# A change to a kernel

A Trainium2 kernel in raw Bass. Each change is traced through the code before it is run; then its result is given, and at the end why.

## The inputs

From the reference program:

~~~python
D_MODEL = 1024
BATCH = 1
SEQ = 512
DEPTH = 2
N_META = 16
EPS = 1e-6
A_HEADS = 4
A_WIDTH = D_MODEL
A_HEAD_DIM = A_WIDTH // A_HEADS
A_CHUNK = 64
B_WIDTH = D_MODEL
B_BLOCKS = 8
B_BLOCK_DIM = B_WIDTH // B_BLOCKS
B_CONV = 4
LRU_C = 8.0
C_HEADS = D_MODEL // 128
C_QK_DIM = D_MODEL // (2 * C_HEADS)
C_V_DIM = 2 * C_QK_DIM
ROT_DIM = C_QK_DIM // 4
ROPE_THETA = 500000.0
Q_BLOCK = 128
D_FF = 4 * D_MODEL
N_AB = (DEPTH + 1) // 2
N_C = DEPTH // 2
AB_SPLITS = [A_WIDTH, A_WIDTH, A_WIDTH, A_WIDTH, A_HEADS, A_HEADS, B_WIDTH, B_WIDTH]
AB_IN = sum(AB_SPLITS)
C_SPLITS = [C_HEADS * 2 * C_QK_DIM, C_HEADS * 2 * C_QK_DIM, C_HEADS * C_V_DIM]
C_IN = sum(C_SPLITS)
HEAD_DIM = 64
N_EVEN = (DEPTH + 1) // 2
N_ODD = DEPTH // 2
NORM_EPS = 1e-6
D_FF_2 = ((8 * D_MODEL // 3 + 255) // 256) * 256
POOL_WINDOWS = (2, 4, 8, 16)
POOL_GROUPS = len(POOL_WINDOWS)
POOL_WIDTH = D_MODEL // 4
POOL_GC = POOL_WIDTH // POOL_GROUPS
ATTN_Q_HEADS = (3 * D_MODEL // 4) // HEAD_DIM
def setup_inputs(seed=0):
    out = dict(first_inputs(seed))
    for name, value in second_inputs(seed + 1).items():
        if name != "x":
            out[name + "_2"] = value
    return out
def setup_inputs(seed=0):
    import zlib
    import numpy as np
    out = dict(_drawn_inputs(seed))
    spreads = {}
    factors = {'lru_b_r': 64.0,
     'lru_b_i': 52.262,
     'ev_sink_2': 8.0,
     'cv_dw_b_2': 6.577,
     'cv_ln_g_2': 4.577,
     'cv_ln_b_2': 26.56,
     'ssm_conv_b_2': 3.775,
     'ssm_D_2': 10.31,
     'ssm_norm_w_2': 5.222}
    for name, (base, spread) in spreads.items():
        noise = np.random.default_rng([zlib.crc32(name.encode()), seed]).standard_normal(out[name].shape)
        drawn = base * np.exp(spread * noise) if base else spread * noise
        out[name] = jnp.asarray(drawn.astype(out[name].dtype))
    for name, factor in factors.items():
        out[name] = (out[name] * factor).astype(out[name].dtype)
    return out
~~~

## The kernel

This version passes the check below. Parts that the changes do not touch are left out, as marked.

~~~python
import math
from contextlib import ExitStack
import numpy as np
import concourse.bass as bass
from concourse import mybir
P = 128
D = 1024
DT = D // P
META = 16
SEQ = 512
T1 = META + SEQ
T2 = SEQ
A_HEADS, A_DIM = 4, 256
CONV1 = 4
LRU_C = 8.0
C_HEADS, C_QK, C_V = 8, 64, 128
# ... lines 17 to 22 left out
HD = 64
# ... lines 24 to 30 left out
CHUNKS = {}
def _plan():
# ... lines 33 to 35 left out
        CHUNKS[name] = n
# ... lines 37 to 48 left out
    def ffn(i):
# ... lines 50 to 84 left out
def build(nc, xT, weights, vecs, mats, lru_w, pool_w, rope1, rope2, pool_inv, out):
    f32, f32r = mybir.dt.float32, mybir.dt.float32r
    ALU, ACT, AX = mybir.AluOpType, mybir.ActivationFunctionType, mybir.AxisListType
    tt, stt, ts = nc.vector.tensor_tensor, nc.vector.scalar_tensor_tensor, nc.vector.tensor_scalar
    mm = nc.tensor.matmul
    ctx = ExitStack()
    with ctx:
# ... lines 92 to 97 left out
        YH, YL = sb("y_hi", [P, DT, T1], f32r), sb("y_lo", [P, DT, T1], f32r)
        RAW = sb("w_raw", [P, 4, DT * P])
        WH, WL = sb("w_hi", [P, 2, DT * P], f32r), sb("w_lo", [P, 2, DT * P], f32r)
        ident = sb("ident", [P, P])
# ... lines 102 to 109 left out
        SM = sb("small", [P, 64])
        ident_b, mask_b = sb("ident_bf16", [P, P], mybir.dt.bfloat16), sb("mask_bf16", [P, P], mybir.dt.bfloat16)
        C_SUM = sb("c_sums", [P, 34])
        COL = sb("columns", [P, 144])
        RS, ACC = sb("scale", [P, T1]), sb("square_sum", [P, T1])
        AR = sb("arena", [P, 35 * T1])
        def area(at, tiles, width=T1):
            return AR[:, at * T1:at * T1 + tiles * width].rearrange("p (f t) -> p f t", t=width)
        G = ctx.enter_context(nc.psum_tensor("psum", [P, 8, 512], f32))
        GF = G[:, :, :].rearrange("p b n -> p (b n)")
        SCR = area(29, 6)
        SQ = [SCR[:, i, :] for i in range(2)]
        VAR, DEV = SCR[:, 4, 0:T2], SCR[:, 5, 0:T2]
        HSQ = [area(i, 1)[:, 0, :] for i in (26, 27, 28, 33)]
        VCOL, SCOL, RCOL = (COL[:, 8 * i:8 * i + 8] for i in range(3))
        HVAR, HDEV, HCOL = (COL[:, 24 + 40 * i:64 + 40 * i] for i in range(3))
# ... lines 126 to 141 left out
        h_ready, h_high, h_low = sem("h_ready"), sem("h_high"), sem("h_low")
        silu_done = sem("silu_done")
        ones_ready = sem("ones_ready")
        out_done = sem("out_done")
        st = {k: sem(k) for k in (
            "lru_w", "lru_sp", "lru_xc", "lru_ps", "lru_sg", "lru_ex", "lru_v", "lru_sq", "lru_h", "lru_ge",
# ... lines 148 to 154 stand in the diff
            "o_fe", "o_gp", "o_gt", "o_gu", "o_dg", "o_w", "o_m", "o_y", "o_yd", "o_z", "o_g", "o_gc", "o_mu", "o_xm", "o_sl")}
        block = ctx.enter_context(nc.Block())
        def is1(n):
            return n < CHUNKS["c_out"]
        def slots(n):
            return 2 if is1(n) else 4
# ... lines 161 to 202 left out
        def split_high(act, n, i, c):
# ... lines 204 to 206 left out
            nc.scalar.activation(WH[:, (n + c) % 2, :], RAW[:, (n + c) % 4, :], ACT.Copy).then_inc(high_ready, 1)
        def pool_stream(pool, begin, end):
            def one(n, i, c):
                pool.wait_ge(high_ready, 4 * i + n + c + 1)
                nc.gpsimd.tensor_tensor(WL[:, (n + c) % 2, :], RAW[:, (n + c) % 4, :], WH[:, (n + c) % 2, :],
                                        ALU.subtract).then_inc(low_ready, 1)
            fours(pool, end - begin, lambda i, c: one(begin, i, c))
        def product(pe, n, count, hi, lo, kt=8, start=0, follow=False, parts=None):
            w = width(n)
            if start >= count:
                return
            if not start and not follow and parts is None:
                pe.wait_ge(psum_free, n + 4)
            def step(i, c, waits=False):
                pe.wait_ge(low_ready, 4 * i + n + c + 1)
                pe.wait_ge(psum_free, 4 * i + n + c - slots(n) + 1 + 4)
                o = acc(n, c)
                banks = o.shape[1]
                ws = (n + c) % 2
                last = None
                for k in range(kt):
                    if waits:
                        pe.wait_ge(h_low, parts + k + 1)
                    for p, (wt, x) in enumerate(((WH, hi), (WH, lo), (WL, hi))):
                        for a in range(banks):
                            last = mm(o[:, a, :], wt[:, ws, k * P:k * P + P],
                                      x[:, k, a * (w // banks):(a + 1) * (w // banks)],
                                      start=(k == 0 and p == 0), stop=(k == kt - 1 and p == 2))
                last.then_inc(tile_done, 1)
            if parts is not None:
                step(0, 0, True)
                start = 1
            fours(pe, count, step, start=start)
# ... lines 240 to 260 left out
        def take_scaled_add(dve, n, count, dst, w):
            def step(i, c):
# ... lines 263 to 265 left out
                tt(toks(t, n), acc(n, c), toks(RS[:, 0:w], n), ALU.mult).then_inc(psum_free, 1)
# ... lines 267 to 269 left out
        def norm_act(act, name, srcs, w, beside=None):
            q, base, size = NORMS[name]
            for f, src in enumerate(srcs):
                if base + f >= 2:
                    act.wait_ge(sum_in, base + f - 1)
                nc.scalar.activation(SCR[:, (base + f) % 2, 0:w], src, ACT.Square).then_inc(sq_in, 1)
# ... lines 276 to 278 left out
            nc.scalar.activation(SCR[:, 5, 0:w], SCR[:, 4, 0:w], ACT.Sqrt).then_inc(std_in, 1)
# ... lines 280 to 290 left out
        def norm_dve_stats(dve, name, w, dims):
# ... lines 292 to 296 left out
            nc.vector.reciprocal(SCR[:, 4, 0:w], SCR[:, 5, 0:w])
            dve.drain()
        def split_act(act, name, his, w, start=0):
            for f, hi in enumerate(his, start):
                tmp = SCR[:, 2 + f % 2, 0:w]
                act.wait_ge(h_ready, READY_AT[name] + f + 1)
                nc.scalar.activation(hi, tmp, ACT.Copy).then_inc(h_high, 1)
        def norm_split_dve(dve, srcs, gains, his, los, w, base):
            n = len(srcs)
            def make(f):
                stt(SCR[:, 2 + f % 2, 0:w], srcs[f], gains[f], SCR[:, 4, 0:w], ALU.mult,
# ... lines 308 to 311 left out
            for f in range(n):
                dve.wait_ge(h_high, base + f + 1)
                if f < 2:
                    dve.drain()
                tt(los[f], SCR[:, 2 + f % 2, 0:w], his[f], ALU.subtract).then_inc(h_low, 1)
# ... lines 317 to 320 left out
        SPLIT_AT, READY_AT = {}, {}
        order = [("lru", 8), ("mh", 8)]
        order += [(f"mlp0_{p}", f) for p, f in enumerate(FF1_PARTS)] + [("ch", 8)]
        order += [(f"mlp1_{p}", f) for p, f in enumerate(FF1_PARTS)]
        def ffn_order(i):
            return [(f"ffn{i}_{p}", f) for p, f in enumerate(FF2_PARTS)]
        order += ffn_order(0) + [("e_pool", 2), ("e_attn", 6)] + ffn_order(1) + ffn_order(2)
        order += [("o_g", 4), ("ssm", 8)] + ffn_order(3)
        at = ready = 0
        for name, size in order:
# ... lines 331 to 337 stand in the diff
        SCALES = ["mix0", "mlp0", "mix1", "mlp1"]
        PREPS = ["mix0", "mlp0", "mix1", "mlp1", "f0", "even", "f1", "f2", "odd", "f3"]
        PREP_GAIN = {"mix0": ("norm_mix", 0), "mlp0": ("norm_mlp", 0), "mix1": ("norm_mix", 1), "mlp1": ("norm_mlp", 1),
                     "f0": ("norm_w_2", 0), "even": ("norm_w_2", 2), "f1": ("norm_w_2", 4), "f2": ("norm_w_2", 6),
                     "odd": ("norm_w_2", 8), "f3": ("norm_w_2", 10)}
        SUMS = ["mix0", "mlp0", "mix1", "mlp1", "final", "f0p", "evenp", "f1p", "f2p", "oddp", "f3p"]
        SQUARES = {}
# ... lines 345 to 347 left out
        def resid(block2):
            return [H[:, f, META:T1] if block2 else H[:, f, :] for f in range(DT)]
# ... lines 350 to 356 left out
        def square(act, name, f, src, w):
            dst = ACC if f == 0 else SQ[f % 2]
            nc.scalar.activation(dst[:, 0:w], src, ACT.Square).then_inc(squared, 1)
# ... lines 360 to 364 left out
        def parts_of(name):
            return (YH, YL) if name == "mix0" else (XH, XL)
        def high_part(act, name, f, w):
            r = resid(not wide(name))[f]
            nc.scalar.activation(parts_of(name)[0][:, f, 0:w], r, ACT.Copy, scale=prep_gain(name, f)).then_inc(x_high, 1)
        def low_part(dve, name, f, w):
# ... lines 371 to 373 left out
            stt(lo[:, f, 0:w], r, prep_gain(name, f), hi[:, f, 0:w], ALU.mult, ALU.subtract).then_inc(x_low, 1)
# ... lines 375 to 389 left out
        def root_act(act, name, w):
            act.wait_ge(mean_ready, SUMS.index(name) + 1)
            n = len(token_tiles(w))
            nc.scalar.activation(SCOL[:, 0:n], VCOL[:, 0:n], ACT.Sqrt).then_inc(dev_ready, 1)
        def root_dve(dve, name, w, scale=1.0):
# ... lines 395 to 399 left out
            nc.vector.reciprocal(RCOL[:, 0:n], SCOL[:, 0:n]).then_inc(root_ready, 1)
        def scale_act(act, name, w, func):
            act.wait_ge(spread, SUMS.index(name) + 1)
            nc.scalar.activation(RS[:, 0:w], GF[:, 3072:3072 + w], func).then_inc(scale_ready, 1)
        WIDE_SUMS = ["f0", "even", "f1", "f2", "odd", "f3"]
        def first_tiles(pe, name, n, more=None):
# ... lines 406 to 410 left out
            def passes(c, k):
                o = acc(n, c)
                parts = o.shape[1]
# ... lines 414 to 431 left out
            else:
                for k in range(DT):
# ... lines 434 to 437 left out
                    src = ACC if k == 0 else SQ[k % 2]
                    mm(G[:, 4, :], ones[:, :], src[:, 0:T2], start=(k == 0), stop=(k == DT - 1)).then_inc(wide_summed, 1)
        def first_act(act, name, n, func=ACT.Copy):
# ... lines 441 to 444 left out
            else:
                split_high(act, n + 2, 0, 0)
                act.wait_ge(wide_mean, WIDE_SUMS.index(name) + 1)
                nc.scalar.activation(DEV, VAR, ACT.Sqrt).then_inc(wide_dev, 1)
# ... lines 449 to 469 left out
        def tail_dve(dve, n, name, w, finish, low):
# ... lines 471 to 475 left out
            for f in range(DT):
# ... lines 477 to 479 left out
                dve.sem_inc(psum_free, 1)
# ... lines 481 to 502 left out
        def post_dve(dve, name, g, scale, y=None):
# ... lines 504 to 506 left out
            if name == "final":
                for f in range(DT + 2):
                    if f < DT:
                        stt(r[f], r[f], g[f], ps, ALU.mult, ALU.mult).then_inc(updated, 1)
                    if f >= 2:
                        low_part(dve, AFTER[name], f - 2, T2)
            else:
                y = YF if y is None else y
                def term(f):
                    stt(SCR[:, 2 + f % 2, 0:T2], y[:, f, 0:T2], g[f], ps, ALU.mult, ALU.mult).then_inc(term_ready, 1)
# ... lines 517 to 530 left out
        def heads_pe(pe, heads, size, base, bc, w, beside=None):
            tiles = token_tiles(w)
            nt = len(tiles)
            if beside:
                beside(0)
            for h in range(heads):
                pe.wait_ge(hn_sq, base + size * (h + 1))
                for j, (t0, _, _) in enumerate(tiles):
                    for e in range(size):
                        last = mm(G[:, 4, nt * h + j:nt * h + j + 1], HSQ[(size * h + e) % 4][:, t0:t0 + P], ones[:, 0:1],
                                  start=(e == 0), stop=(e == size - 1))
                last.then_inc(hn_sum, 1)
            if beside:
                beside(1)
            pe.wait_ge(hn_rec, 1 if base == 0 else 2)
            for h in range(heads):
                if beside and h == heads // 2:
                    beside(2)
                if h >= 2:
                    pe.wait_ge(hn_used, bc + h - 1)
                for j, (t0, t1, m) in enumerate(tiles):
                    last = mm(GF[:, HB[h % 2] + t1:HB[h % 2] + t1 + m],
                              HCOL[:, nt * h + j:nt * h + j + 1].broadcast_to([P, P]), ident[:, t1 - t0:t1 - t0 + m],
                              start=True, stop=True)
                last.then_inc(hn_bc, 1)
            if beside:
                beside(3)
        HB = (2048, 3072)
        def heads_act(act, name, src, heads, size, base, bc, hi, w, beside=None):
            cols = len(token_tiles(w)) * heads
            for i in range(heads * size):
                if i >= 4:
                    act.wait_ge(hn_sum, bc + (i - 4) // size + 1)
                nc.scalar.activation(HSQ[i % 4][:, 0:w], src[:, i, 0:w], ACT.Square).then_inc(hn_sq, 1)
            if beside:
                beside(1)
            act.wait_ge(hn_var, 1 if base == 0 else 2)
            nc.scalar.activation(HDEV[:, 0:cols], HVAR[:, 0:cols], ACT.Sqrt).then_inc(hn_dev, 1)
            if not beside:
                split_act(act, name, [hi[:, i, 0:w] for i in range(heads * size)], w)
                return
            n = heads * size
            for k in range(2):
                beside(2 + k)
                split_act(act, name, [hi[:, i, 0:w] for i in range(k * n // 2, (k + 1) * n // 2)], w, k * n // 2)
            beside(4)
        def heads_dve(dve, name, src, heads, size, dims, g, base, bc, hi, lo, w, beside=None, floor=None):
            cols = len(token_tiles(w)) * heads
            if beside:
                beside(0)
            dve.wait_ge(hn_sum, bc + heads)
            if floor is None:
                ts(HVAR[:, 0:cols], G[:, 4, 0:cols], 1.0 / dims, EPS, ALU.mult, ALU.add).then_inc(hn_var, 1)
            else:
                stt(HVAR[:, 0:cols], G[:, 4, 0:cols], 1.0 / dims, floor, ALU.mult, ALU.add).then_inc(hn_var, 1)
            dve.wait_ge(hn_dev, 1 if base == 0 else 2)
            nc.vector.reciprocal(HCOL[:, 0:cols], HDEV[:, 0:cols]).then_inc(hn_rec, 1)
            n = heads * size
            if beside:
                beside(1)
            def make(i):
                h = i // size
                if i % size == 0:
                    dve.wait_ge(hn_bc, bc + h + 1)
                last = stt(SCR[:, 2 + i % 2, 0:w], src[:, i, 0:w], g[i], GF[:, HB[h % 2]:HB[h % 2] + w],
                           ALU.mult, ALU.mult).then_inc(h_ready, 1)
            make(0)
            for i in range(n):
                dve.drain()
                half = beside and i + 1 == n // 2
                if i + 1 < n and not half:
                    make(i + 1)
                dve.wait_ge(h_high, SPLIT_AT[name][0] + i + 1)
                last = tt(lo[:, i, 0:w], SCR[:, 2 + i % 2, 0:w], hi[:, i, 0:w], ALU.subtract).then_inc(h_low, 1)
                if (i + 1) % size == 0:
                    dve.drain()
                    dve.sem_inc(hn_used, 1)
                if half:
                    beside(2)
                    make(i + 1)
            if beside:
                beside(3)
            dve.drain()
# ... lines 614 to 619 left out
        def mlp_act(act, l):
            w = width(CHUNKS[f"mlp{l}_up0"])
            first_act(act, f"mlp{l}", CHUNKS[f"mlp{l}_up0"], ACT.Square)
            for p, f in enumerate(FF1_PARTS):
                n = CHUNKS[f"mlp{l}_up{p}"]
                def hidden(i, c):
                    act.wait_ge(psum_free, 4 * i + n + c + 1 + 4)
                    nc.scalar.activation(YH[:, 4 * i + c, 0:w], SCR[:, 2 + c % 2, 0:w], ACT.Square).then_inc(h_high, 1)
# ... lines 628 to 638 left out
        def mlp_dve(dve, l):
# ... lines 640 to 642 left out
            for p, f in enumerate(FF1_PARTS):
                n, s = CHUNKS[f"mlp{l}_up{p}"], SPLIT_AT[f"mlp{l}_{p}"][0]
                def step(i, c):
# ... lines 646 to 651 left out
                    dve.wait_ge(h_high, 4 * i + s + c + 1)
                    tt(YL[:, 4 * i + c, 0:w], SCR[:, c % 2, 0:w], YH[:, 4 * i + c, 0:w], ALU.subtract).then_inc(h_low, 1)
# ... lines 654 to 670 left out
        def ffn_act(act, i):
            first_act(act, f"f{i}", CHUNKS[f"ffn{i}_up0"])
            for p, f in enumerate(FF2_PARTS):
                n = CHUNKS[f"ffn{i}_up{p}"]
                def work(j, c):
# ... lines 676 to 679 left out
                    else:
                        nc.scalar.activation(YH[:, 2 * j + c // 2, 0:T2], SCR[:, c // 2, 0:T2],
                                             ACT.Copy).then_inc(h_high, 1)
# ... lines 683 to 692 left out
        def ffn_dve(dve, i):
            first_dve(dve, f"f{i}", CHUNKS[f"ffn{i}_up0"])
            for p, f in enumerate(FF2_PARTS):
                n, (s, _) = CHUNKS[f"ffn{i}_up{p}"], SPLIT_AT[f"ffn{i}_{p}"]
                u = i * sum(FF2_PARTS) + sum(FF2_PARTS[:p])
                def step(j, c):
# ... lines 699 to 701 left out
                    if c % 2 == 0:
                        tt(SCR[:, 2 + c // 2, 0:T2], acc(n, c)[:, 0, :], RS[:, 0:T2], ALU.mult).then_inc(psum_free, 1)
# ... lines 704 to 707 left out
                    dve.wait_ge(h_high, 2 * j + s + c // 2 + 1)
                    tt(YL[:, 2 * j + c // 2, 0:T2], SCR[:, c // 2, 0:T2], YH[:, 2 * j + c // 2, 0:T2],
                       ALU.subtract).then_inc(h_low, 1)
# ... lines 711 to 748 left out
        def lru_act(act):
            nc.scalar.activation(SM[:, 8:16], V[:, VEC["lam"]:VEC["lam"] + 8], ACT.Abs)
            act.drain()
            nc.scalar.activation(SM[:, 16:24], SM[:, 8:16], ACT.Exp, scale=-1.0).then_inc(st["lru_sp"], 1)
# ... lines 753 to 759 left out
            for f in range(DT):
# ... lines 761 to 770 left out
                nc.scalar.activation(TH, RG, ACT.Tanh, scale=DECAY[:, f:f + 1]).then_inc(st["lru_ex"], 1)
                split_high(act, CHUNKS["qk"] + 2, f // 2, 2 * (f % 2))
                act.wait_ge(st["lru_v"], f + 1)
                nc.scalar.activation(VV, UU, ACT.Sqrt, scale=-1.0).then_inc(st["lru_sq"], 1)
                act.wait_ge(h_ready, READY_AT["lru"] + f + 1)
                nc.scalar.activation(XH[:, f, :], SCR[:, 2 + f % 2, :], ACT.Copy).then_inc(h_high, 1)
# ... lines 777 to 792 left out
        def lru_dve(dve):
# ... lines 794 to 812 left out
            for f in range(DT):
# ... lines 814 to 816 left out
                stt(UU, UU, 1.0, TH, ALU.add, ALU.mult).then_inc(st["lru_v"], 1)
# ... lines 818 to 831 left out
                dve.wait_ge(h_high, SPLIT_AT["lru"][0] + f + 1)
                tt(XL[:, f, :], SCR[:, 2 + f % 2, :], XH[:, f, :], ALU.subtract).then_inc(h_low, 1)
                dve.drain()
                dve.sem_inc(st["lru_h"], 1)
                for c, dst in enumerate((MQ, MK)):
                    n = CHUNKS["qk"] + 2 * f + c
                    dve.wait_ge(tile_done, n + 1)
                    tt(toks(dst[:, f, :], n), acc(n, 0), toks(RS[:, :], n), ALU.mult).then_inc(psum_free, 1)
# ... lines 840 to 842 left out
        QA, KA, VF = area(0, 8), area(8, 8), area(26, 8)
        VT = AR[:, 16 * T1:16 * T1 + 4 * D].rearrange("p (j m) -> p j m", m=D)
        VT_META = AR[:, 24 * T1:24 * T1 + D]
# ... lines 846 to 856 left out
        def vt_act(act, done, copied, vt, rest):
            for f in range(DT):
# ... lines 859 to 862 left out
                nc.scalar.activation(rest[0:META, P * f:P * f + P], GF[0:META, bank + 512:bank + 640],
                                     ACT.Copy).then_inc(copied, 1)
# ... lines 865 to 871 left out
        def mlstm_pe(pe):
# ... lines 873 to 919 left out
            pe.wait_ge(st["ml_h"], A_HEADS)
# ... lines 921 to 924 left out
        def mlstm_act(act):
# ... lines 926 to 930 left out
            nc.scalar.activation(RE, RE, ACT.Exp, scale=-1.0).then_inc(st["ml_abs"], 1)
# ... lines 932 to 935 left out
            for h in range(A_HEADS):
# ... lines 937 to 940 left out
                nc.scalar.activation(EMB, GF[:, 1024:1024 + T1], ACT.Copy).then_inc(st["ml_bcc"], 1)
# ... lines 942 to 960 left out
        def mlstm_dve(dve):
            for s, row, bias in (("gi", GI, "i_bias"), ("gf", GX, "f_bias")):
# ... lines 963 to 965 left out
                ts(row, row, vec(bias, 0, A_HEADS), None, ALU.add).then_inc(psum_free, 1)
# ... lines 967 to 986 left out
            nc.vector.tensor_copy(ACOL[0:META, 16:20], GF[0:META, 2064:2068]).then_inc(st["ml_col"], 1)
            for h in range(A_HEADS):
                dve.wait_ge(st["ml_bcc"], h + 1)
                for j in range(N_TT):
                    s, r, c0 = N_TT * h + j, tail(j), P * j
                    dve.drain()
                    stt(DM[0:r, c0:c0 + r], NMB[0:r, c0:c0 + r], ACOL[0:r, 4 * j + h:4 * j + h + 1],
# ... lines 994 to 996 left out
                    stt((PM0, PM1)[s % 2][0:r, c0:T1], GF[0:r, c0:T1], A_DIM ** -0.5, DM[0:r, c0:T1],
# ... lines 998 to 1001 left out
                nc.vector.reciprocal(RC2, RC)
# ... lines 1003 to 1012 left out
            heads_dve(dve, "mh", MQ, A_HEADS, 2, A_DIM, gains("mlstm_norm", 0), 0, 0, YH, YL, T1,
# ... lines 1014 to 1017 left out
        ROT_W = [area(34, 1)[:, 0, :], ACC[:, :]]
        E0, E1 = ([area(26 + 2 * c + i, 1)[:, 0, :] for i in range(2)] for c in range(2))
        PT = AR[:, 30 * T1:30 * T1 + 4 * T2].rearrange("p (j m) -> p j m", m=T2)
        PT_META = AR[0:META, 30 * T1 + 4 * T2:30 * T1 + 5 * T2]
        LAM, GAIN_C, RSUM, SHARE = (SM[:, a:a + 1] for a in (40, 41, 42, 43))
        NEGM = [SM[:, 44 + 2 * i:46 + 2 * i] for i in range(2)]
        SUM0, SUM1 = C_SUM[:, 0:32], [C_SUM[:, 32 + i:33 + i] for i in range(2)]
# ... lines 1025 to 1030 stand in the diff
            return [first] if i < 3 else [first, first + 1]
        def unit_of_pair(use):
            return QT * (use // 5) + min(use % 5, 3)
        def score_parts(n, c):
            h, i = C_UNITS[n]
            w = META + P * (i + 1)
            uses = score_pairs(n)
# ... lines 1038 to 1041 left out
        def score_view(n, c):
            parts = score_parts(n, c)
            b, w = parts[0][0], parts[0][2]
            return G[:, b:b + len(parts), 0:w]
        def rot_pe(pe, f):
            src = (QA, KA)[f // DT]
# ... lines 1048 to 1050 left out
            for a in range(2):
                last = mm(G[:, 4 + a, 0:T1 // 2], rot1, src[:, f % DT, a * (T1 // 2):(a + 1) * (T1 // 2)],
                          start=True, stop=True)
            last.then_inc(st["c_rot"], 1)
        def rope_dve(dve, f):
            src = (QA, KA)[f // DT][:, f % DT, :]
            dve.drain()
            tt(ROT_W[0], src, ROPE[:, 0, :], ALU.mult)
# ... lines 1059 to 1061 left out
            tt(src, ROT_W[0], ROT_W[1], ALU.add).then_inc(st["c_rope"], 1)
        def values_pe(pe, f):
# ... lines 1064 to 1068 left out
            nc.tensor.transpose(G[0:META, O_BANK, 0:P], VF[:, f, 0:META], ident[:, :]).then_inc(st["c_vt"], 1)
        def values_act(act, f):
            act.wait_ge(st["c_vt"], f + 1)
            nc.scalar.activation(VT[:, :, P * f:P * f + P],
                                 G[:, T_BANK, :].rearrange("p (j m) -> p j m", m=P), ACT.Copy)
            nc.scalar.activation(VT_META[0:META, P * f:P * f + P], G[0:META, O_BANK, 0:P],
                                 ACT.Copy).then_inc(st["c_vc"], 1)
        def diff_pe(pe):
            first_tiles(pe, "mix1", CHUNKS["cq"])
            product(pe, CHUNKS["cq"], 8, XH, XL, start=2, follow=True)
            for f in range(DT):
                rot_pe(pe, f)
                product(pe, CHUNKS["ck"] + f, 1, XH, XL, follow=True)
            for f in range(DT):
                rot_pe(pe, DT + f)
                product(pe, CHUNKS["cv"] + f, 1, XH, XL, follow=True)
# ... lines 1085 to 1091 left out
            def scores(n):
                h, i = C_UNITS[n]
                t0 = META + P * i
                held = score_pairs(n)[-1] - 3
                if held >= 0:
                    pe.wait_ge(st["c_e"], unit_of_pair(held) + 1)
                for a in range(len(score_parts(n, 0))):
                    for c in range(2):
                        bank, k0, k1 = score_parts(n, c)[a]
                        rows = slice(C_QK * c, C_QK * c + C_QK)
                        mm(G[:, bank, 0:k1 - k0], QA[rows, h, t0:t0 + P], KA[rows, h, k0:k1], start=True, stop=k1 <= t0)
                for c in range(2):
# ... lines 1104 to 1141 stand in the diff
            act_idle(act, CHUNKS["ck"], 8)
            for f in range(DT):
                act_idle(act, CHUNKS["cv"] + f, 1)
                if f:
                    values_act(act, f - 1)
            values_act(act, DT - 1)
            act.wait_ge(st["c_lam"], 1)
            nc.scalar.activation(SM[:, 52:54], SM[:, 50:52], ACT.Exp).then_inc(st["c_lex"], 1)
            def exponents(n):
                act.wait_ge(st["c_mx"], n + 1)
                if n >= 2:
                    act.wait_ge(st["c_pt"], n - 1)
                w = META + P * (C_UNITS[n][1] + 1)
                for c, (e, total) in enumerate(((E0[n % 2], SUM0[:, n:n + 1]), (E1[n % 2], SUM1[n % 2]))):
                    s = score_view(n, c)
# ... lines 1157 to 1175 stand in the diff
            cl = V[:, VEC["c_lambda"]:VEC["c_lambda"] + 256].rearrange("p (a b m) -> p a b m", a=2, b=2)
            lp = SCR[:, 2, 0:128].rearrange("p (a m) -> p a m", a=2)
            tt(lp, cl[:, :, 0, :], cl[:, :, 1, :], ALU.mult)
            dve.drain()
            nc.vector.reduce_sum(SM[:, 50:52], lp, AX.X).then_inc(st["c_lam"], 1)
            nc.vector.tensor_copy(ident_b[:, :], ident[:, :])
            nc.vector.tensor_copy(mask_b[:, :], mask_le).then_inc(st["c_mask"], 1)
            n = CHUNKS["cq"]
            take(dve, n, 8, lambda ps, i, c: stt(toks(QA[:, 4 * i + c, :], n), ps, C_QK ** -0.5, toks(RS[:, :], n),
# ... lines 1185 to 1192 left out
            tt(LAM, SM[:, 53:54], SM[:, 52:53], ALU.subtract)
            dve.drain()
            ts(LAM, LAM, -LAMBDA_INIT, None, ALU.add)
            ts(GAIN_C, vec("subln"), 1.0 - LAMBDA_INIT, None, ALU.mult)
            def maxima(n):
                dve.wait_ge(st["c_s"], n + 1)
                h, i = C_UNITS[n]
                if i < 3:
                    bank = score_parts(n, 0)[0][0]
                    last = nc.vector.reduce_max(NEGM[n % 2], G[:, bank:bank + 2, 0:META + P * (i + 1)], AX.X, negate=True)
# ... lines 1203 to 1206 left out
            def head_out(h):
                dve.wait_ge(st["c_pv"], h + 1)
                nc.vector.tensor_copy(QA[:, h, 0:T2], G[:, O_BANK, :]).then_inc(st["c_o"], 1)
            maxima(0)
            for n, (h, i) in enumerate(C_UNITS):
                if n + 1 < len(C_UNITS):
# ... lines 1213 to 1215 left out
                w = META + P * (i + 1)
                dve.wait_ge(st["c_e"], n + 1)
                nc.vector.reciprocal(RSUM, SUM1[n % 2])
                dve.drain()
                stt(SHARE, RSUM, LAM, SUM0[:, n:n + 1], ALU.mult, ALU.mult)
                dve.drain()
                stt(E0[n % 2][:, 0:w], E1[n % 2][:, 0:w], SHARE, E0[n % 2][:, 0:w], ALU.mult,
                    ALU.add).then_inc(st["c_pd"], 1)
                if i == 0 and h:
                    head_out(h - 1)
            head_out(C_HEADS - 1)
            dve.drain()
            tt(SUM0, SUM0, SUM0, ALU.mult)
# ... lines 1229 to 1235 stand in the diff
        def final_act(act):
            post_act(act, "final")
        def final_dve(dve):
            post_dve(dve, "final", gains("norm_final", 0), 1.0)
        EU, EQ, EK, EV, KD = area(0, 2), area(2, 6), area(8, 2), area(10, 2), area(12, 4)
        EVT = AR[:, 16 * T1:16 * T1 + 4 * 256].rearrange("p (j m) -> p j m", m=256)
# ... lines 1242 to 1247 left out
        EMX, ENM, ESUM, ESK, ERS = (SM[:, a:a + 4] for a in (0, 4, 8, 12, 16))
# ... lines 1249 to 1252 left out
        def even_pe(pe):
            first_tiles(pe, "even", CHUNKS["eu"])
            for s, m in (("eq", 6), ("ek", 2), ("ev", 2)):
                product(pe, CHUNKS[s], m, XH, XL, follow=True)
            pe.wait_ge(psum_free, CHUNKS["e_out"] + 4)
            for f in range(2):
                last = None
                for j in range(NB):
                    last = nc.tensor.transpose(G[:, 4 + f, P * j:P * j + P], EV[:, f, P * j:P * j + P], ident[:, :])
                last.then_inc(st["e_vt"], 1)
            for f in range(10):
# ... lines 1264 to 1266 left out
                if f < 6:
                    last = mm(G[:, bank + 1, :], rot2, EQ[:, f, 0:T2], start=True, stop=True)
# ... lines 1269 to 1279 left out
            pe.wait_ge(h_low, split_end("e_pool"))
# ... lines 1281 to 1296 left out
            for h in range(Q_HEADS):
# ... lines 1298 to 1308 left out
                if h % 2 == 0 and h:
                    pe.wait_ge(h_low, SPLIT_AT["e_attn"][0] + h // 2)
# ... lines 1311 to 1317 left out
        def even_act(act):
# ... lines 1319 to 1323 left out
            for f in range(2):
                act.wait_ge(st["e_vt"], f + 1)
                nc.scalar.activation(EVT[:, :, P * f:P * f + P],
                                     G[:, 4 + f, :].rearrange("p (j m) -> p j m", m=P), ACT.Copy).then_inc(st["e_vc"], 1)
            split_act(act, "e_pool", [YH[:, f, 0:T2] for f in range(2)], T2)
            def pair_high(p):
                act.wait_ge(st["e_pv"], 2 * p + 2)
                nc.scalar.activation(YH[:, 2 + p, 0:T2], G[:, 7, :], ACT.Copy).then_inc(h_high, 1)
            for h in range(Q_HEADS):
# ... lines 1333 to 1335 left out
                for n in range(NB):
                    w = P * (band(n)[1] - band(n)[0] + 1)
                    nc.scalar.activation(EPM[:, n, 0:w], G[:, n, 0:w], ACT.Exp, bias=ENM[:, n:n + 1],
                                         scale=HD ** -0.5, accum_out=ESUM[:, n:n + 1])
# ... lines 1340 to 1345 left out
                nc.scalar.activation(EPT[:, :, :], GF[:, 2048:2048 + 10 * P].rearrange("p (j m) -> p j m", m=P),
                                     ACT.Copy).then_inc(st["e_ptc"], 1)
# ... lines 1348 to 1372 left out
        def even_dve(dve):
# ... lines 1374 to 1395 left out
            for f in range(2):
                dve.wait_ge(h_high, SPLIT_AT["e_pool"][0] + f + 1)
                tt(YL[:, f, 0:T2], SCR[:, 2 + f, 0:T2], YH[:, f, 0:T2], ALU.subtract).then_inc(h_low, 1)
            def pair_low(p):
                dve.wait_ge(h_high, SPLIT_AT["e_attn"][0] + p + 1)
                tt(YL[:, 2 + p, 0:T2], G[:, 7, :], YH[:, 2 + p, 0:T2], ALU.subtract).then_inc(h_low, 1)
# ... lines 1402 to 1507 left out
        def odd_act(act):
# ... lines 1509 to 1517 left out
            def step(i, c):
                split_high(act, CHUNKS["xbc"] + 2, i, c)
                if not (isinstance(i, int) and 4 * i + c == CONV_K // 2):
                    for e in range(2):
                        for f in range(2):
                            x, wj = tap(2 + f, 8 * i + 2 * c + 1 + e)
                            act.wait_ge(st["o_gu"], 16 * i + 4 * c + 2 * e + f + 1)
                            nc.scalar.activation(TAP[2 * e + f], x, ACT.Copy, scale=wj).then_inc(st["o_gt"], 1)
# ... lines 1526 to 1536 left out
            act.wait_ge(st["o_g"], 1)
# ... lines 1538 to 1540 left out
            for f in range(4):
                nc.scalar.activation(YH[:, f, 0:T2], CO[f], ACT.Copy).then_inc(h_high, 1)
            act.wait_ge(h_low, split_end("o_g"))
            for f in range(DT):
                act.wait_ge(st["o_xt"], f + 1)
                nc.scalar.activation(XST[:, :, P * f:P * f + P],
                                     G[:, 5 + f % 2, :].rearrange("p (j m) -> p j m", m=P), ACT.Copy).then_inc(st["o_xc"], 1)
            def sums(h):
# ... lines 1549 to 1551 left out
                nc.scalar.activation(FE[h % 2], G[:, 4:6, :], ACT.Copy).then_inc(st["o_fe"], 1)
            sums(0)
            for h in range(SSM_HEADS):
                for j in range(NB):
# ... lines 1556 to 1571 left out
                    act.sem_inc(st["o_w"], 1)
# ... lines 1573 to 1586 left out
        def odd_dve(dve):
# ... lines 1588 to 1605 left out
            def step(i, c):
# ... lines 1607 to 1609 left out
                tt(x[:, 2:2 + T2], acc(CHUNKS["xbc"], c)[:, 0, :], RS[:, 0:T2], ALU.mult).then_inc(psum_free, 1)
# ... lines 1611 to 1629 left out
            dve.sem_inc(st["o_gc"], 1)
# ... lines 1631 to 1646 left out
            tt(ER, SR, OA, ALU.subtract).then_inc(st["o_dt"], 2)
# ... lines 1648 to 1651 left out
            last.then_inc(st["o_g"], 1)
# ... lines 1653 to 1656 left out
            for f in range(4):
                dve.wait_ge(h_high, SPLIT_AT["o_g"][0] + f + 1)
                tt(YL[:, f, 0:T2], CO[f], YH[:, f, 0:T2], ALU.subtract).then_inc(h_low, 1)
            dve.wait_ge(st["o_si"], 16 + 1)
            dve.drain()
            def diagonal(t):
# ... lines 1663 to 1669 left out
                stt(wd[:, P:2 * P], FE[h % 2][:, 1, d0:d1], COLS[:, 128 + 32 * j + 16 + h:128 + 32 * j + 17 + h], mask_le,
                    ALU.subtract, ALU.subtract).then_inc(st["o_dg"], 1)
# ... lines 1672 to 1718 left out
        def _(sp):
# ... lines 1720 to 1724 left out
            for dst, src in ((ident[:, :], mats[:, 0, :]), (LRU_W, lru_w), (MATS[:, :, :], mats[:, 1:9, :]),
                             (PW[:, :, :], pool_w), (ROPE[:, :, :], rope1)):
                sp.dma_start(dst, src).then_inc(const_loaded, 16)
            stream(sp)
            for f in range(DT):
                sp.wait_ge(updated, 8 * UPDATES.index("f3p") + f + 1)
                sp.dma_start(out[P * f:P * f + P, :], H[:, f, META:T1]).then_inc(out_done, 16)
            sp.wait_ge(out_done, 16 * DT)
        @block.gpsimd
        def _(pool):
            at = 0
            for name, stage in (("f0p", "eu"), ("evenp", "ffn1_up0"), ("f1p", "ffn2_up0"),
# ... lines 1737 to 1741 left out
                if name == "oddp":
# ... lines 1743 to 1745 left out
                    pool.sem_inc(st["o_gu"], 4)
                    def step(i, c):
                        pool.wait_ge(high_ready, 4 * i + n + c + 1)
                        nc.gpsimd.tensor_tensor(WL[:, (n + c) % 2, :], RAW[:, (n + c) % 4, :], WH[:, (n + c) % 2, :],
                                                ALU.subtract).then_inc(low_ready, 1)
# ... lines 1751 to 1759 left out
                    pool.sem_inc(st["o_gc"], 1)
# ... lines 1761 to 1967 left out
~~~

## The check

Each version is built for the chip and then run in the instruction-level simulator with its race detector on. The run must end, and the outputs must be finite and agree with the reference within bounds. A version can fail by a data race, a semaphore race, a deadlock, NaN or inf, wrong values, a read of memory that it has not written, or a refusal by the build. The simulator fills memory that was never written with NaN and refuses most reads of bytes that still belong to an earlier tile.

## Change 1, to the kernel above

~~~diff
--- before.py
+++ after.py
@@ -148,7 +148,7 @@
             "ml_gate", "ml_abs", "ml_m", "ml_em", "ml_tr", "ml_col", "ml_vt", "ml_vc", "ml_bc", "ml_bcc",
             "ml_s", "ml_dg", "ml_d", "ml_p", "ml_pv", "ml_h", "ml_sig", "ml_rc", "ml_og",
             "c_lam", "c_lex", "c_mask", "c_rot", "c_rope", "c_vt", "c_vc", "c_s", "c_mx", "c_e", "c_pd", "c_pt",
-            "c_ptc", "c_pv", "c_o",
+            "c_ptc", "c_pv", "c_o", "c_ss", "c_dev", "c_sq", "c_root", "c_onl", "c_onh", "c_ot",
             "e_pool", "e_pm", "e_rot", "e_rope", "e_vt", "e_vc", "e_s", "e_mx", "e_e", "e_p", "e_pt", "e_ptc",
             "e_pv", "e_o", "inv_loaded",
             "o_dt", "o_ab", "o_a", "o_tr", "o_col", "o_cv", "o_si", "o_xt", "o_xc", "o_cb", "o_bc",
@@ -331,7 +331,7 @@
             SPLIT_AT[name] = (at, size)
             READY_AT[name] = ready
             at += size
-            if not (name.startswith(("mlp0_", "mlp1_", "ffn")) or name in ("e_attn", "o_g")):
+            if not (name.startswith(("mlp0_", "mlp1_", "ffn")) or name in ("ch", "e_attn", "o_g")):
                 ready += size
         def split_end(name):
             return sum(SPLIT_AT[name])
@@ -1025,6 +1025,9 @@
         QT = T2 // P
         C_UNITS = [(h, i) for h in range(C_HEADS) for i in range(QT)]
         T_BANK, O_BANK = 6, 7
+        C_SS, C_DEV, C_ROOT = (COL[:, 32 * i:32 * i + 32] for i in range(3))
+        def transposed(n):
+            return n + 1 + (n + 1) // QT
         def score_pairs(n):
             h, i = C_UNITS[n]
             first = 5 * h + i
@@ -1104,38 +1107,49 @@
                     bank, k0, _ = score_parts(n, c)[-1]
                     last = mm(G[:, bank, t0 - k0:t0 - k0 + P], ident_b[:, :], mask_b[:, :], start=False, stop=True)
                 last.then_inc(st["c_s"], 1)
-            def head_values(h):
-                pe.wait_ge(st["c_ptc"], QT * (h + 1))
-                mm(G[:, O_BANK, :], VT_META[0:META, P * h:P * h + P], PT_META[:, :], start=True, stop=False)
-                for b in range(QT):
-                    last = mm(G[:, O_BANK, P * b:T2], VT[:, b, P * h:P * h + P], PT[:, b, P * b:T2],
-                              start=False, stop=(b == QT - 1))
-                last.then_inc(st["c_pv"], 1)
+            def values(n):
+                h, i = C_UNITS[n]
+                pe.wait_ge(st["c_ptc"], transposed(n))
+                if i == 0 and h:
+                    pe.wait_ge(st["c_o"], h)
+                out = G[:, O_BANK, P * i:P * i + P]
+                mm(out, PT_META[:, P * i:P * i + P], VT_META[0:META, P * h:P * h + P], start=True, stop=False)
+                for b in range(i + 1):
+                    last = mm(out, PT[:, b, P * i:P * i + P], VT[:, b, P * h:P * h + P], start=False, stop=(b == i))
+                if i == QT - 1:
+                    last.then_inc(st["c_pv"], 1)
             scores(0)
             scores(1)
             for n, (h, i) in enumerate(C_UNITS):
                 if n + 2 < len(C_UNITS):
                     scores(n + 2)
-                if i == 0 and h:
-                    head_values(h - 1)
                 pe.wait_ge(st["c_pd"], n + 1)
                 if n:
-                    pe.wait_ge(st["c_ptc"], n)
+                    pe.wait_ge(st["c_ptc"], transposed(n - 1))
                 e = E0[n % 2]
                 for b in range(i + 1):
                     k0 = META + P * b
-                    nc.tensor.transpose(G[:, T_BANK, P * b:P * b + P], e[:, k0:k0 + P], ident[:, :])
+                    last = nc.tensor.transpose(G[:, T_BANK, P * b:P * b + P], e[:, k0:k0 + P], ident[:, :])
                 if i < 3:
-                    to = G[0:META, T_BANK, 384:512]
-                else:
-                    to = G[0:META, O_BANK, 0:P]
-                    if h:
-                        pe.wait_ge(st["c_o"], h)
-                nc.tensor.transpose(to, e[:, 0:META], ident[:, :]).then_inc(st["c_pt"], 1)
-            head_values(C_HEADS - 1)
-            heads_pe(pe, C_HEADS, 1, 8, A_HEADS, T2)
+                    last = nc.tensor.transpose(G[0:META, T_BANK, 384:512], e[:, 0:META], ident[:, :])
+                last.then_inc(st["c_pt"], 1)
+                if n:
+                    values(n - 1)
+                if i == 3:
+                    pe.wait_ge(st["c_ptc"], transposed(n) - 1)
+                    nc.tensor.transpose(G[0:META, T_BANK, 384:512], e[:, 0:META], ident[:, :]).then_inc(st["c_pt"], 1)
+            values(len(C_UNITS) - 1)
+            for h in range(C_HEADS):
+                pe.wait_ge(st["c_onl"], h + 1)
+                pe.wait_ge(st["c_onh"], h + 1)
+                if h >= 4:
+                    pe.wait_ge(h_low, SPLIT_AT["ch"][0] + h - 3)
+                for i in range(QT):
+                    last = nc.tensor.transpose(G[:, h % 4, P * i:P * i + P], QA[:, h, P * i:P * i + P], ident[:, :])
+                last.then_inc(st["c_ot"], 1)
             pe.wait_ge(psum_free, CHUNKS["c_out"] + 4)
-            product(pe, CHUNKS["c_out"], 8, YH, YL, parts=SPLIT_AT["ch"][0])
+            pe.wait_ge(h_low, split_end("ch"))
+            product(pe, CHUNKS["c_out"], 8, YH, YL, follow=True)
         def diff_act(act):
             first_act(act, "mix1", CHUNKS["cq"])
             act_idle(act, CHUNKS["cq"], 8, start=1)
@@ -1157,19 +1171,44 @@
                     last = nc.scalar.activation(e[:, 0:w].rearrange("p (a t) -> p a t", a=s.shape[1]), s, ACT.Exp,
                                                 bias=NEGM[n % 2][:, c:c + 1], accum_out=total)
                 last.then_inc(st["c_e"], 1)
+            def squares(h):
+                act.drain()
+                act.wait_ge(st["c_o"], h + 1)
+                for i in range(QT):
+                    last = nc.scalar.activation(RS[:, P * i:P * i + P], QA[:, h, P * i:P * i + P], ACT.Square,
+                                                accum_out=C_SS[:, QT * h + i:QT * h + i + 1])
+                last.then_inc(st["c_ss"], 1)
             exponents(0)
             for n, (h, i) in enumerate(C_UNITS):
                 if n + 1 < len(C_UNITS):
                     exponents(n + 1)
-                if i == 0 and h:
+                if h and i < 3:
                     act.wait_ge(st["c_pv"], h)
-                act.wait_ge(st["c_pt"], n + 1)
-                nc.scalar.activation(PT[:, 0:i + 1, P * i:P * i + P],
-                                     G[:, T_BANK, 0:P * i + P].rearrange("p (j m) -> p j m", m=P), ACT.Copy)
-                src = G[0:META, T_BANK, 384:512] if i < 3 else G[0:META, O_BANK, 0:P]
-                nc.scalar.activation(PT_META[:, P * i:P * i + P], src, ACT.Copy).then_inc(st["c_ptc"], 1)
-            act.wait_ge(st["c_o"], C_HEADS)
-            heads_act(act, "ch", QA, C_HEADS, 1, 8, A_HEADS, YH, T2)
+                act.wait_ge(st["c_pt"], transposed(n) - (i == 3))
+                last = nc.scalar.activation(PT[:, 0:i + 1, P * i:P * i + P],
+                                            G[:, T_BANK, 0:P * i + P].rearrange("p (j m) -> p j m", m=P), ACT.Copy)
+                if i == 3:
+                    last.then_inc(st["c_ptc"], 1)
+                    act.wait_ge(st["c_pt"], transposed(n))
+                nc.scalar.activation(PT_META[:, P * i:P * i + P], G[0:META, T_BANK, 384:512],
+                                     ACT.Copy).then_inc(st["c_ptc"], 1)
+                if i == 2 and h:
+                    squares(h - 1)
+            squares(C_HEADS - 1)
+            act.wait_ge(st["c_dev"], 1)
+            nc.scalar.activation(C_DEV, C_DEV, ACT.Sqrt).then_inc(st["c_sq"], 1)
+            act.wait_ge(st["c_root"], 1)
+            def scaled(h):
+                for i in range(2):
+                    last = nc.scalar.activation(QA[:, h, P * i:P * i + P], QA[:, h, P * i:P * i + P], ACT.Copy,
+                                                scale=C_ROOT[:, QT * h + i:QT * h + i + 1])
+                last.then_inc(st["c_onl"], 1)
+            scaled(0)
+            for h in range(C_HEADS):
+                if h + 1 < C_HEADS:
+                    scaled(h + 1)
+                act.wait_ge(st["c_ot"], h + 1)
+                nc.scalar.activation(YH[:, h, 0:T2], G[:, h % 4, :], ACT.Copy, scale=GAIN_C).then_inc(h_high, 1)
             tail_act(act, CHUNKS["c_out"], "mlp1", resid(True), T2, True)
         def diff_dve(dve):
             first_dve(dve, "mix1", CHUNKS["cq"])
@@ -1229,7 +1268,22 @@
             dve.drain()
             ts(SUM0, SUM0, EPS, None, ALU.mult)
             dve.drain()
-            heads_dve(dve, "ch", QA, C_HEADS, 1, C_V, [GAIN_C] * C_HEADS, 8, A_HEADS, YH, YL, T2, floor=SUM0)
+            dve.wait_ge(st["c_ss"], C_HEADS)
+            stt(C_DEV, C_SS, 1.0 / C_V, SUM0, ALU.mult, ALU.add).then_inc(st["c_dev"], 1)
+            dve.wait_ge(st["c_sq"], 1)
+            nc.vector.reciprocal(C_ROOT, C_DEV)
+            dve.drain()
+            dve.sem_inc(st["c_root"], 1)
+            def scaled(h):
+                o = QA[:, h, 2 * P:4 * P].rearrange("p (j m) -> p j m", m=P)
+                r = C_ROOT[:, QT * h + 2:QT * h + 4].rearrange("p (j m) -> p j m", m=1)
+                tt(o, o, r.broadcast_to([P, 2, P]), ALU.mult).then_inc(st["c_onh"], 1)
+            scaled(0)
+            for h in range(C_HEADS):
+                if h + 1 < C_HEADS:
+                    scaled(h + 1)
+                dve.wait_ge(h_high, SPLIT_AT["ch"][0] + h + 1)
+                stt(YL[:, h, 0:T2], G[:, h % 4, :], GAIN_C, YH[:, h, 0:T2], ALU.mult, ALU.subtract).then_inc(h_low, 1)
             dve.drain()
             r = resid(True)
             tail_dve(dve, CHUNKS["c_out"], "mlp1", T2, lambda ps, f: tt(r[f], ps[:, 0, :], r[f], ALU.add), True)
~~~

### Trace

1. Hunks in order.
 - Semaphores `c_ss, c_dev, c_sq, c_root, c_onl, c_onh, c_ot` added.
 - "ch" no longer advances `ready`.
 - `C_SS, C_DEV, C_ROOT` = COL 0:32, 32:64, 64:96; `transposed(n)`.
 - PE: `values(n)` per unit into a quarter of `O_BANK` (7); the meta transpose always goes to `T_BANK` (6) 384:512; output transposes go to banks `h % 4`; `heads_pe` goes, and c_out waits for all of `h_low`.
 - ACT: `squares` into RS and C_SS, split PT copies, root, scaling, YH from PSUM.
 - DVE: variance, reciprocal, half of the scaling, YL.

2. Counts. `n + 1 + (n + 1) // QT` gives 1, 2, 3, 5, 6, 7, 8, 10, and 40 for n=31. PE increments `c_pt` once for i<3 and twice for i=3: 24+16=40. ACT increments `c_ptc` in the same way: 40. `values(31)` waits for 40, which is reached.

3. Unit 3 handshake. PE fills all 512 columns of bank 6, so `c_pt` becomes 4. ACT waits for `transposed(3) - 1` = 4, copies PT, and `c_ptc` becomes 4. PE runs `values(2)` (needs 3), waits for 4, then writes meta at 384:512; `c_pt` becomes 5. ACT waits for 5, copies, and `c_ptc` becomes 5. Unit 4 on PE waits `transposed(3)` = 5 before rewriting bank 6. No overlap of PE write and ACT read remains.

4. `exponents(n)` still has `act.wait_ge(st["c_pt"], n - 1)`, now a looser bound. Could `exponents(5)` overwrite E0[1] while unit 3's meta transpose still reads it? It waits only for 4, and the meta transpose makes 5. However, `exponents(5)` is called in ACT's iteration 4, and iteration 3 held `act.wait_ge(st["c_pt"], transposed(n))` = 5 earlier in the same stream. In general iteration n-2 has already waited for `transposed(n-2)`, so the loose wait is redundant. At n=31, iteration 29 waited for 37.

5. PT reuse. Unit 4 rewrites PT columns 0:128 that `values(0)` read. `if h and i < 3: act.wait_ge(st["c_pv"], h)` waits for `values(3)`, the last of head 0. For i=3 the waits of the three earlier units stand before it on ACT. Within a head, the column blocks P*i are disjoint.

6. Cycle at head change, h=1. PE iteration 4: transposes, then `values(3)` (c_ptc 5, reached in ACT iteration 3), giving `c_pv` 1. ACT iteration 4 gets `c_pv` 1. DVE iteration 4 increments `c_pd` to 5 before `head_out(0)` waits for `c_pv` 1. PE iteration 5 runs `values(4)`, which waits `c_o` 1, available from that. ACT `squares(0)` in iteration 6 also waits `c_o` 1.
 The score look-ahead: `scores(7)` in PE iteration 5 holds pair 9-3=6, unit 5, so `c_e` 6; ACT does `exponents(5)` at the start of iteration 4. `scores(8)` in iteration 6 holds pair 7, unit 6; that is ACT iteration 5's first act. `scores(9)` in iteration 7 holds pair 8, unit 7; ACT iteration 6's first act. No cycle appears. Lines 1203-1206 and 1213-1215 are left out.

7. Bank 7 groups. Each quarter begins with `start=True`, which clears the written bits of the whole bank. Is an unfinished quarter lost? The groups finish one after another in PE order. As the Trainium skill's PSUM page states, the clear touches bits and not data, so finished quarters stay readable. `head_out` reads after `c_pv`; the next head's quarter 0 waits `c_o`.

8. Shapes and values. `mm(out, PT_META[...], VT_META...)`: K=16, output [128 tokens, 128 dims]; `PT[:, b, P*i:...]` against `VT[:, b, ...]` has K=128, b≤i, exactly the blocks written by `PT[:, 0:i + 1, ...]`. So QA[:, h, P*i:] holds tokens on partitions and value dims along the free axis. `C_SS` column QT*h+i matches `SUM0[:, n:n + 1]`. Variance = SS/128 + EPS*SUM0², matching the old floor form.

9. COL aliases. C_SS covers VCOL, SCOL, RCOL and 8 columns of HVAR. Those serve "mix1" and "mh"; the RS scale for mix1 is already consumed by cq, ck and cv before scores. For "mlp1" they are rewritten after the tail, after DVE has read C_SS before `c_dev`. C_ROOT at 64:96 does not meet VCOL..RCOL (0:24).

10. RS as dump. DVE's `toks(RS...)` reads precede `c_o`, which `squares` awaits. `act.drain()` precedes each new head, and quarters are disjoint. The later write follows `c_ss`, `c_dev` and ACT's wait for it. Closed by `act.wait_ge(st["c_dev"], 1)`.

11. Root chain. DVE waits `c_ss` 8, after a drain behind `ts(SUM0...)`; writes C_DEV; ACT takes the Sqrt in place; DVE waits `c_sq`, writes C_ROOT, drains, then `sem_inc(c_root)`. ACT reads C_ROOT only after that; DVE's own read follows the drain.

12. Scaling. ACT does columns 0:256 and DVE 256:512 of QA[:, h], disjoint. DVE's write follows `c_ss` 8, so squares have finished reading. The broadcast operand is [P,2,1] to [P,2,128], all SBUF at partition 0.

13. Output transposes. PE waits `c_onl` and `c_onh` for h+1; both engines' last score-bank reads stand before those increments. For h=4, bank 0 is reused after `h_low` base+1, the YL read of head 0, which itself waited for `h_high` of head 0. For h=7 the wait is base+4. ACT reads bank h, then DVE reads it after `h_high`: no two engines in one bank. DVE issues `scaled(h+1)` before its wait, so PE is always fed.

14. Operands. The result has value dims on partitions, matching GAIN_C [P,1]. `stt(YL, G, GAIN_C, YH, mult, subtract)` has one PSUM input, and YH is written as f32r by ACT, as the product needs. `scale=GAIN_C` is a legal [128,1] pointer by the Trainium skill's ScalarE page. GAIN_C was written by DVE long before, ordered through later waits.

15. Removed waits. `heads_act` awaited `c_o` 8; `squares(7)` waits 8. `parts=` gave per-k `h_low` waits; now `split_end("ch")` covers all eight, and hence every read of banks 0-3 before c_out writes. `psum_free` c_out+4 is still awaited, and `follow=True` skips only that duplicate. "ch" no longer increments `h_ready`, and the excluded name keeps READY_AT of e_pool in step. The `hn_*` second round disappears on all three engines together.

16. Tail scratch. SQ and SCR overlap E1 and PT. PE's last PT read gives `c_pv` 8, then `c_o` 8, awaited by ACT; DVE's last E1 read precedes `c_dev`. Closed.

17. Weighing. No fault survived. The riskiest access is E0 being overwritten under the unit-3 meta transpose, closed by `act.wait_ge(st["c_pt"], transposed(n))` one iteration earlier. What remains unseen is the left-out part of the maxima code. The version is expected to pass.

Verdict before the run: it passes the check (chance of passing: 86 in 100).

### Result

The version passed the check. It also gave the right result on a Trainium2 chip.

## Why change 1 passed

A near version failed with a semaphore race:

~~~text
SemaphoreRace: PE (I-19802) waits for semaphore $199 c_on >= 2, which can be met by Activation (I-2084) (incremented it to 1), Activation (I-2086) (incremented it to 2) and also by DVE (I-7585) (incremented it to 3), DVE (I-7586) (incremented it to 4): on hardware the wait may pass after either.
~~~

From that version to this one:

~~~diff
--- before.py
+++ after.py
@@ -149,5 +149,5 @@
             "ml_s", "ml_dg", "ml_d", "ml_p", "ml_pv", "ml_h", "ml_sig", "ml_rc", "ml_og",
             "c_lam", "c_lex", "c_mask", "c_rot", "c_rope", "c_vt", "c_vc", "c_s", "c_mx", "c_e", "c_pd", "c_pt",
-            "c_ptc", "c_pv", "c_o", "c_ss", "c_dev", "c_root", "c_on", "c_ot",
+            "c_ptc", "c_pv", "c_o", "c_ss", "c_dev", "c_sq", "c_root", "c_onl", "c_onh", "c_ot",
             "e_pool", "e_pm", "e_rot", "e_rope", "e_vt", "e_vc", "e_s", "e_mx", "e_e", "e_p", "e_pt", "e_ptc",
             "e_pv", "e_o", "inv_loaded",
@@ -1141,5 +1141,6 @@
             values(len(C_UNITS) - 1)
             for h in range(C_HEADS):
-                pe.wait_ge(st["c_on"], 2 * h + 2)
+                pe.wait_ge(st["c_onl"], h + 1)
+                pe.wait_ge(st["c_onh"], h + 1)
                 if h >= 4:
                     pe.wait_ge(h_low, SPLIT_AT["ch"][0] + h - 3)
@@ -1196,5 +1197,5 @@
             squares(C_HEADS - 1)
             act.wait_ge(st["c_dev"], 1)
-            nc.scalar.activation(C_DEV, C_DEV, ACT.Sqrt).then_inc(st["c_dev"], 1)
+            nc.scalar.activation(C_DEV, C_DEV, ACT.Sqrt).then_inc(st["c_sq"], 1)
             act.wait_ge(st["c_root"], 1)
             def scaled(h):
@@ -1202,5 +1203,5 @@
                     last = nc.scalar.activation(QA[:, h, P * i:P * i + P], QA[:, h, P * i:P * i + P], ACT.Copy,
                                                 scale=C_ROOT[:, QT * h + i:QT * h + i + 1])
-                last.then_inc(st["c_on"], 1)
+                last.then_inc(st["c_onl"], 1)
             scaled(0)
             for h in range(C_HEADS):
@@ -1270,5 +1271,5 @@
             dve.wait_ge(st["c_ss"], C_HEADS)
             stt(C_DEV, C_SS, 1.0 / C_V, SUM0, ALU.mult, ALU.add).then_inc(st["c_dev"], 1)
-            dve.wait_ge(st["c_dev"], 2)
+            dve.wait_ge(st["c_sq"], 1)
             nc.vector.reciprocal(C_ROOT, C_DEV)
             dve.drain()
@@ -1277,5 +1278,5 @@
                 o = QA[:, h, 2 * P:4 * P].rearrange("p (j m) -> p j m", m=P)
                 r = C_ROOT[:, QT * h + 2:QT * h + 4].rearrange("p (j m) -> p j m", m=1)
-                tt(o, o, r.broadcast_to([P, 2, P]), ALU.mult).then_inc(st["c_on"], 1)
+                tt(o, o, r.broadcast_to([P, 2, P]), ALU.mult).then_inc(st["c_onh"], 1)
             scaled(0)
             for h in range(C_HEADS):
~~~

The easiest place to break is the handoff of `QA[:, h, ...]` to the output transposes. ACT scales columns 0:256 and DVE scales 256:512, each unordered against the other. Each engine issues `scaled(0)` and `scaled(1)` before its first wait inside the loop: ACT then waits for `c_ot`, DVE for `h_high`.

The near version let both increment `c_on`, and PE waited for `2 * h + 2`. For h=0 that is 2, which ACT's two increments meet alone, before DVE has scaled anything of head 0; DVE's two alone would meet it too. PE could then transpose a half that is still unscaled or being written. The message says this: `c_on >= 2` can be met by Activation I-2084 and I-2086, and also by DVE I-7585 and I-7586.

This version has `pe.wait_ge(st["c_onl"], h + 1)` and `pe.wait_ge(st["c_onh"], h + 1)`. Only ACT increments `c_onl` and only DVE increments `c_onh`, each in its own order, so reaching h + 1 on both means that both halves of head h are done.

The rule comes from the message: a wait must not be satisfiable by one engine's increments and also by another engine's, when nothing orders them. An increment that the wait did not count is safe when it is ordered after the wait or after the increments that the wait counted. The near diff also splits `c_dev` into `c_dev` and `c_sq`. There DVE's increment, ACT's wait for 1 and ACT's increment form a chain; the message does not name it.

The trace in hindsight. The forecast was right. Step 13 decided it: PE waits on `c_onl` and `c_onh` for h+1. It did not test that each has a single incrementing engine, which the near version's run shows to be the point, and step 17 named the E0 overwrite as riskiest instead. One false attribution, step 15: "`heads_act` awaited `c_o` 8". That wait, `act.wait_ge(st["c_o"], C_HEADS)`, stood in `diff_act` before the call. The recounted numbers stand: 40 for both counters, `transposed(29)` = 37, `c_e` 6 for `scores(7)`. Steps 6 and 17 left the unprinted `maxima` lines open; the pass settles them for the simulator, and the reported chip run gave the right result.

To carry over. When two unordered engines each finish half of a buffer and one consumer waits for both, check whether one engine's run-ahead alone can reach a shared count; one semaphore per producer, each waited on, rules that out.
